# A change to a kernel

A Trainium2 kernel in Tile. Each change is traced through the code before it is run; then its result is given, and at the end why.

## The inputs

From the reference program:

~~~python
D_MODEL = 2048
BATCH = 1
SEQ = 256
DEPTH = 2
N_A_LAYERS = DEPTH // 2
N_B_LAYERS = DEPTH - N_A_LAYERS
GLA_HEADS = 4
GLA_DK = D_MODEL // 2
GLA_DV = D_MODEL
GLA_HK = GLA_DK // GLA_HEADS
GLA_HV = GLA_DV // GLA_HEADS
GATE_RANK = 16
GATE_TAU = 16.0
GLA_CHUNK = 64
GLA_IN = 2 * GLA_DK + 2 * GLA_DV + GATE_RANK
DIFF_HEADS = 8
DIFF_HD = D_MODEL // DIFF_HEADS // 2
Q_BLOCK = 128
LAMBDA_INIT_STD = 0.1
REL_BUCKETS = 32
REL_MAX_EXACT = REL_BUCKETS // 2
REL_MAX_DIST = 128
D_FF = ((8 * D_MODEL // 3 + 255) // 256) * 256
EPS = 1e-6
kernel_name = "yoco_gla_diffattn_hybrid"
_drawn_inputs = setup_inputs
def setup_inputs(seed: int = 0) -> dict:
    key = jax.random.key(seed)
    ks = jax.random.split(key, 24)
    f32 = jnp.float32
    def nrm(k, shape, scale):
        return jax.random.normal(k, shape, f32) * scale
    def gain(k, shape):
        return 1.0 + 0.05 * jax.random.normal(k, shape, f32)
    return {
        "x": nrm(ks[0], (BATCH, SEQ, D_MODEL), 1.0),
        "rel_bias_table": nrm(ks[1], (REL_BUCKETS, DIFF_HEADS), 0.5),
        "kv_norm_g": gain(ks[2], (D_MODEL,)),
        "w_kv": nrm(ks[3], (D_MODEL, 2 * D_MODEL), D_MODEL ** -0.5),
        "gla_w_in": nrm(ks[4], (N_A_LAYERS, D_MODEL, GLA_IN), D_MODEL ** -0.5),
        "gla_w_fgate": nrm(ks[5], (N_A_LAYERS, GATE_RANK, GLA_DK), GATE_RANK ** -0.5),
        "gla_b_fgate": nrm(ks[6], (N_A_LAYERS, GLA_DK), 0.1),
        "gla_norm_g": gain(ks[7], (N_A_LAYERS, GLA_HV)),
        "gla_w_out": nrm(ks[8], (N_A_LAYERS, GLA_DV, D_MODEL), GLA_DV ** -0.5),
        "diff_w_q": nrm(ks[9], (N_B_LAYERS, D_MODEL, D_MODEL), D_MODEL ** -0.5),
        "diff_lam_q1": nrm(ks[10], (N_B_LAYERS, DIFF_HD), LAMBDA_INIT_STD),
        "diff_lam_k1": nrm(ks[11], (N_B_LAYERS, DIFF_HD), LAMBDA_INIT_STD),
        "diff_lam_q2": nrm(ks[12], (N_B_LAYERS, DIFF_HD), LAMBDA_INIT_STD),
        "diff_lam_k2": nrm(ks[13], (N_B_LAYERS, DIFF_HD), LAMBDA_INIT_STD),
        "diff_subln_g": gain(ks[14], (N_B_LAYERS, 2 * DIFF_HD)),
        "diff_w_out": nrm(ks[15], (N_B_LAYERS, D_MODEL, D_MODEL), D_MODEL ** -0.5),
        "pre_mix_g": gain(ks[16], (DEPTH, D_MODEL)),
        "post_mix_g": gain(ks[17], (DEPTH, D_MODEL)),
        "pre_ffn_g": gain(ks[18], (DEPTH, D_MODEL)),
        "post_ffn_g": gain(ks[19], (DEPTH, D_MODEL)),
        "ffn_w_gate_up": nrm(ks[20], (DEPTH, D_MODEL, 2 * D_FF), D_MODEL ** -0.5),
        "ffn_w_down": nrm(ks[21], (DEPTH, D_FF, D_MODEL), D_FF ** -0.5),
    }
def setup_inputs(seed=0):
    import zlib
    import numpy as np
    out = dict(_drawn_inputs(seed))
    spreads = {}
    factors = {}
    for name, (base, spread) in spreads.items():
        noise = np.random.default_rng([zlib.crc32(name.encode()), seed]).standard_normal(out[name].shape)
        drawn = base * np.exp(spread * noise) if base else spread * noise
        out[name] = __import__('jax').numpy.asarray(drawn.astype(out[name].dtype))
    for name, factor in factors.items():
        out[name] = (out[name] * factor).astype(out[name].dtype)
    return out
~~~

## The kernel

This version passes the check below.

~~~python
import math
from contextlib import ExitStack
import numpy as np
import concourse.bass as bass
import concourse.tile as tile
from concourse import mybir
from concourse._compat import with_exitstack
from concourse.masks import make_identity
F32 = mybir.dt.float32
F32R = mybir.dt.float32r
U8 = mybir.dt.uint8
AF = mybir.ActivationFunctionType
ALU = mybir.AluOpType
AX = mybir.AxisListType
P = 128
D = 2048
SEQ = 256
KT = D // P
C = 512
D_FF = 5632
GLA_HEADS = 4
GLA_DK = 1024
GATE_RANK = 16
GATE_TAU = 16.0
CHUNK = 64
DIFF_HEADS = 8
DIFF_HD = 128
REL_BUCKETS = 32
REL_MAX_EXACT = 16
REL_MAX_DIST = 128
EPS = 1e-6
NEG = -1.0e30
LAMBDA_INIT = 0.8 - 0.6 * math.exp(-0.3 * 1)
FF_GROUPS = ((0, 1, 2), (3, 4, 5, 6), (7, 8, 9, 10))
SKEW = 7
CHAIN = (3, 4, 6, 8)
NRAW, NRING = 4, 9
def weight_stream():
    out = []
    def chunk(name, n, ns=8, s0=0):
        out.extend((name, (n, s0 + s)) for s in range(ns))
    def block(name, n):
        out.extend((name, (n, s)) for s in range(2))
    def ffn(i):
        for grp in FF_GROUPS:
            for c in grp:
                chunk(f"w_gu{i}", c)
                chunk(f"w_gu{i}", 11 + c)
            for c in range(4):
                chunk(f"w_d{i}", c, 2 * len(grp), 2 * grp[0])
    chunk("gla_w_r", 0)
    block("gla_w_lr", 0)
    for h in range(GLA_HEADS):
        for name in ("gla_w_k", "gla_w_q"):
            block(name, 2 * h)
            block(name, 2 * h + 1)
    for h in range(GLA_HEADS):
        chunk("gla_w_v", h)
        if h + 1 < GLA_HEADS:
            chunk("gla_w_r", h + 1)
    for c in range(4):
        chunk("gla_w_out", c)
    ffn(0)
    for c in range(4):
        chunk("w_v", c)
    for name in ("w_k", "diff_w_q"):
        for n in range(KT):
            block(name, n)
    for c in range(4):
        chunk("diff_w_out", c)
    ffn(1)
    return out
class Trunk:
    def __init__(self, ctx, tc, t):
        self.ctx, self.tc, self.nc, self.t = ctx, tc, tc.nc, t
        def pool(name, **kw):
            return ctx.enter_context(tc.tile_pool(name=name, bufs=1, **kw))
        self.const = pool("const")
        self.big = pool("big")
        self.ring = pool("ring")
        self.hs = pool("hs")
        self.psum = pool("psum", space=bass.MemoryType.PSUM)
        self.dram = pool("dram", space=bass.MemoryType.DRAM)
        self.n = 0
        self.later = []
        self.stream = weight_stream()
        self.subs = {}
        self.raws = {}
        self.n_dma = self.n_conv = self.n_take = self.n_free = 0
        self.pool_lo = set()
        self.cap = 2
        self.ident = self.const.tile([P, P], F32, tag="ident", name="ident")
    def uid(self, s):
        self.n += 1
        return f"{s}_{self.n}"
    def acc(self):
        return self.psum.tile([P, C], F32, tag="acc", name=self.uid("acc"), bufs=6)
    def tp(self):
        return self.psum.tile([P, 4, P], F32, tag="tp", name=self.uid("tp"), bufs=2)
    def scratch(self):
        return self.hs.tile([P, C], F32, tag="hs", name=self.uid("hs"), bufs=3)
    def stat(self, w=4):
        return self.const.tile([P, w], F32, tag=f"stat{w}", name=self.uid("st"), bufs=8)
    def keep(self, name, w=1):
        return self.const.tile([P, w], F32, tag=name, name=name)
    def whole(self, i, shape, name, dt=F32):
        return self.big.tile(shape, dt, tag=f"big{i}", name=name)
    def pair(self, i, what):
        return tuple(self.whole(2 * i + j, [P, KT, SEQ], f"{what}_{n}", F32R) for j, n in enumerate(("hi", "lo")))
    def defer(self, ticks, fn):
        self.later.append([ticks, fn])
    def tick(self):
        for e in self.later:
            e[0] -= 1
        due = [e for e in self.later if e[0] <= 0]
        self.later = [e for e in self.later if e[0] > 0]
        for e in due:
            e[1]()
    def load(self):
        name, idx = self.stream[self.n_dma]
        raw = self.ring.tile([P, 1024], F32, tag="raw", name=self.uid("raw"), bufs=NRAW)
        self.nc.sync.dma_start(raw, self.t[name][idx])
        self.raws[self.n_dma] = raw
        self.n_dma += 1
    def convert(self):
        nc = self.nc
        n = self.n_conv
        if self.n_dma == n:
            self.load()
        raw = self.raws.pop(n)
        hi = self.ring.tile([P, 1024], F32R, tag="hi", name=self.uid("hi"), bufs=NRING)
        nc.scalar.copy(hi, raw)
        lo = self.ring.tile([P, 1024], F32R, tag="lo", name=self.uid("lo"), bufs=NRING)
        eng = nc.gpsimd if n in self.pool_lo else nc.vector
        eng.tensor_tensor(out=lo, in0=raw, in1=hi.bitcast(F32), op=ALU.subtract)
        self.subs[n] = (hi, lo)
        self.n_conv += 1
    def pump(self):
        n = len(self.stream)
        while self.n_conv < min(n, self.n_free + NRING, self.n_take + self.cap):
            self.convert()
            while self.n_dma < min(n, self.n_conv + NRAW):
                self.load()
    def take(self, name, idx):
        n = self.n_take
        assert self.stream[n] == (name, idx), (self.stream[n], name, idx)
        self.n_take += 1
        self.pump()
        return self.subs.pop(n)
    def free(self):
        self.n_free += 1
        self.pump()
    def mm_act(self, ps, aT, b, s, wp, ns):
        nc = self.nc
        hi, lo = aT
        whi, wlo = wp
        for j in range(2):
            kt = 2 * s + j
            ah = hi[:, kt, b * P : (b + 1) * P]
            al = lo[:, kt, b * P : (b + 1) * P]
            rh = whi[:, j * C : (j + 1) * C]
            rl = wlo[:, j * C : (j + 1) * C]
            nc.tensor.matmul(ps, ah, rh, start=(kt == 0), stop=False)
            nc.tensor.matmul(ps, ah, rl, start=False, stop=False)
            nc.tensor.matmul(ps, al, rh, start=False, stop=(kt == 2 * ns - 1))
    def chunk_act(self, aT, w, n, ns, evac, s0=0, head=0, tail=0, hook=None):
        ps = [self.acc(), self.acc()]
        subs = {}
        for s in range(head):
            subs[s] = self.take(w, (n, s0 + s))
            self.mm_act(ps[0], aT, 0, s, subs[s], ns)
            self.tick()
        for s in range(head):
            self.mm_act(ps[1], aT, 1, s, subs[s], ns)
            self.free()
            self.tick()
        for s in range(head, ns - tail):
            wp = self.take(w, (n, s0 + s))
            for b in range(2):
                self.mm_act(ps[b], aT, b, s, wp, ns)
                if s == ns - 1:
                    evac(b, ps[b])
                if hook:
                    hook(s, b)
                if b:
                    self.free()
                self.tick()
        if not tail:
            return
        for s in range(ns - tail, ns):
            subs[s] = self.take(w, (n, s0 + s))
            self.mm_act(ps[0], aT, 0, s, subs[s], ns)
            self.tick()
        evac(0, ps[0])
        for s in range(ns - tail, ns):
            self.mm_act(ps[1], aT, 1, s, subs[s], ns)
            self.free()
            self.tick()
        evac(1, ps[1])
    def block_w(self, ps, aT, w, n):
        nc = self.nc
        hi, lo = aT
        for s in range(2):
            whi, wlo = self.take(w, (n, s))
            for k in range(8):
                kt = 8 * s + k
                lh = whi[:, k * P : (k + 1) * P]
                ll = wlo[:, k * P : (k + 1) * P]
                nc.tensor.matmul(ps, lh, hi[:, kt, :], start=(kt == 0), stop=False)
                nc.tensor.matmul(ps, lh, lo[:, kt, :], start=False, stop=False)
                nc.tensor.matmul(ps, ll, hi[:, kt, :], start=False, stop=(kt == KT - 1))
                if k == 3:
                    self.tick()
            self.free()
            if s == 0:
                self.tick()
    def split_T(self, dst, kt0, src, b):
        nc = self.nc
        tp = self.tp()
        for j in range(4):
            nc.tensor.transpose(tp[:, j, :], src[:, j * P : (j + 1) * P], self.ident)
        hi = dst[0][:, kt0 : kt0 + 4, b * P : (b + 1) * P]
        lo = dst[1][:, kt0 : kt0 + 4, b * P : (b + 1) * P]
        nc.scalar.copy(hi, tp)
        nc.vector.tensor_tensor(out=lo, in0=tp, in1=hi.bitcast(F32), op=ALU.subtract)
    def rstd(self, ss, n, w, out=None):
        nc = self.nc
        st = self.stat()
        rest = EPS
        if w > 1:
            nc.vector.tensor_reduce(out=st[:, 0:1], in_=ss[:, : w - 1], axis=AX.X, op=ALU.add)
            nc.vector.tensor_scalar(
                out=st[:, 3:4], in0=st[:, 0:1], scalar1=1.0 / n, scalar2=EPS, op0=ALU.mult, op1=ALU.add
            )
            rest = st[:, 3:4]
        nc.vector.tensor_scalar(
            out=st[:, 1:2], in0=ss[:, w - 1 : w], scalar1=1.0 / n, scalar2=rest, op0=ALU.mult, op1=ALU.add
        )
        out = st[:, 2:3] if out is None else out
        nc.gpsimd.tensor_tensor(out=out, in0=st[:, 1:2], in1=self.mhalf, op=ALU.pow)
        return out
    def square(self, src, acc):
        junk = self.hs.tile([P, C], F32, tag="junk", name=self.uid("junk"), bufs=1)
        self.nc.scalar.activation(junk[:, : src.shape[-1]], src, AF.Square, accum_out=acc)
    def gain(self, vec, c):
        g = self.hs.tile([P, C], F32, tag="gain", name=self.uid("gain"), bufs=3)
        self.nc.sync.dma_start(g, vec[:, c * C : (c + 1) * C].partition_broadcast(P))
        return g
    def scaled_T(self, dst, b, c, xc, gi):
        nc = self.nc
        tp = self.tp()
        for j in range(4):
            nc.tensor.transpose(tp[:, j, :], xc[:, j * P : (j + 1) * P], self.ident)
        h = self.scratch().rearrange("p (j t) -> p j t", j=4)
        g = self.gcols[:, gi * KT + 4 * c : gi * KT + 4 * c + 4, None].to_broadcast([P, 4, P])
        nc.vector.tensor_tensor(out=h, in0=tp, in1=g, op=ALU.mult)
        hi = dst[0][:, 4 * c : 4 * c + 4, b * P : (b + 1) * P]
        lo = dst[1][:, 4 * c : 4 * c + 4, b * P : (b + 1) * P]
        nc.scalar.copy(hi, h)
        self.defer(
            1, lambda: nc.vector.tensor_tensor(out=lo, in0=h, in1=hi.bitcast(F32), op=ALU.subtract)
        )
    def x_square(self, ss, b, c):
        self.square(self.x[:, b, c * C : (c + 1) * C], ss[:, c : c + 1])
    def row_rstd(self, rs, name):
        nc = self.nc
        ps = self.tp()
        for b in range(2):
            dg = self.scratch()
            nc.vector.tensor_scalar(out=dg[:, :P], in0=self.ident, scalar1=rs[b], scalar2=None, op0=ALU.mult)
            nc.tensor.matmul(ps[:, b, :], self.ones, dg[:, :P], start=True, stop=True)
        r = self.const.tile([P, SEQ], F32, tag="row_rstd", name=name)
        nc.scalar.copy(r, ps[:, :2, :].rearrange("p b t -> p (b t)"))
        return r
    def add_norm(self, fgs, b, ss):
        nc = self.nc
        rs = self.rstd(ss, D, 4)
        def pieces():
            for c, fg in enumerate(fgs):
                xc = self.x[:, b, c * C : (c + 1) * C]
                nc.vector.scalar_tensor_tensor(out=xc, in0=fg, scalar=rs, in1=xc, op0=ALU.mult, op1=ALU.add)
                yield xc
        return pieces()
    def setup(self):
        nc, t = self.nc, self.t
        const = self.const
        self.x = self.whole(4, [P, 2, D], "x_in")
        self.gcols = const.tile([P, 5 * KT], F32, tag="gcols", name="gcols")
        def load_x(b, c):
            sl = slice(c * C, (c + 1) * C)
            nc.sync.dma_start(self.x[:, b, sl], t["x"][b * P : (b + 1) * P, sl])
        load_x(0, 0)
        nc.sync.dma_start(self.gcols, t["gcols"])
        self.load()
        load_x(1, 0)
        self.load()
        for c in range(1, 4):
            load_x(0, c)
            load_x(1, c)
            if c == 1:
                self.load()
                self.load()
        make_identity(nc, self.ident)
        mh = const.tile([P, 1], F32, tag="mhalf", name="mhalf")
        nc.gpsimd.memset(mh, -0.5)
        self.mhalf = mh
        self.scan_mask = const.tile([P, C], F32, tag="scan_mask", name="scan_mask")
        nc.gpsimd.memset(self.scan_mask, 1.0)
        nc.gpsimd.memset(self.scan_mask.rearrange("p (c t) -> p c t", t=CHUNK)[:, :, 0:1], 0.0)
        self.ones = const.tile([P, P], F32, tag="ones", name="ones")
        nc.gpsimd.memset(self.ones, 1.0)
        tri = self.scratch()[:, :P]
        nc.gpsimd.affine_select(
            out=tri, in_=self.ones, pattern=[[1, P]], compare_op=ALU.is_ge, fill=0.0, base=0, channel_multiplier=-1
        )
        self.tri = const.tile([P, P], U8, tag="tri8", name="tri8")
        nc.vector.tensor_copy(self.tri, tri)
    def setup_diff(self):
        nc, t = self.nc, self.t
        const = self.const
        lv = const.tile([P, 4, P], F32, tag="scan_mask", name="lam_vecs")
        for i, name in enumerate(("q1", "k1", "q2", "k2")):
            nc.sync.dma_start(lv[:, i, :], t["diff_lam_" + name].partition_broadcast(P))
        st = const.tile([P, 8], F32, tag="lamst", name="lam_st")
        junk = self.scratch()[:, :P]
        for i in range(2):
            nc.vector.tensor_tensor(out=junk, in0=lv[:, 2 * i, :], in1=lv[:, 2 * i + 1, :], op=ALU.mult)
            nc.vector.tensor_reduce(out=st[:, i : i + 1], in_=junk, axis=AX.X, op=ALU.add)
        nc.scalar.activation(st[:, 2:4], st[:, 0:2], AF.Exp)
        nc.vector.tensor_tensor(out=st[:, 4:5], in0=st[:, 3:4], in1=st[:, 2:3], op=ALU.subtract)
        nc.vector.tensor_scalar(out=st[:, 5:6], in0=st[:, 4:5], scalar1=-LAMBDA_INIT, scalar2=None, op0=ALU.add)
        self.neg_lam = st[:, 5:6]
        oh = self.scratch()[: REL_BUCKETS + 1, :384]
        nc.sync.dma_start(oh, t["onehot"])
        tab = const.tile([REL_BUCKETS + 1, DIFF_HEADS], F32, tag="tab", name="tab")
        nc.gpsimd.memset(tab, NEG)
        nc.sync.dma_start(tab[:REL_BUCKETS, :], t["rel_bias_table"])
        ps = self.acc()
        nc.tensor.matmul(ps[:DIFF_HEADS, :384], tab, oh, start=True, stop=True)
        rev = self.scratch()
        nc.vector.tensor_copy(rev[:DIFF_HEADS, :384], ps[:DIFF_HEADS, :384])
        self.bias_dram = self.dram.tile([DIFF_HEADS, P, 384], F32, tag="bias", name="bias_dram")
        nc.sync.dma_start(self.bias_dram, rev[:DIFF_HEADS, None, :384].to_broadcast([DIFF_HEADS, P, 384]))
        g = self.scratch()[:, :SEQ]
        nc.sync.dma_start(g, t["diff_subln_g"].partition_broadcast(P))
        self.subg = const.tile([P, SEQ], F32, tag="subg", name="subg")
        nc.vector.tensor_scalar(out=self.subg, in0=g, scalar1=1.0 - LAMBDA_INIT, scalar2=None, op0=ALU.mult)
    def gla_decays(self, e, decs, glr, h):
        nc = self.nc
        zp = self.acc()
        for j in range(2):
            m = 2 * h + j
            nc.tensor.matmul(
                zp[:, j * SEQ : (j + 1) * SEQ], self.wf[:, m * P : (m + 1) * P], glr, start=True, stop=True
            )
        t1, t2 = self.scratch(), self.scratch()
        for j in range(2):
            bias = self.bf[:, 2 * h + j : 2 * h + j + 1]
            sl = slice(j * SEQ, (j + 1) * SEQ)
            nc.scalar.activation(t1[:, sl], zp[:, sl], AF.Abs, bias=bias)
            nc.vector.tensor_scalar(
                out=t2[:, sl], in0=zp[:, sl], scalar1=bias, scalar2=0.0, op0=ALU.add, op1=ALU.min
            )
        nc.scalar.activation(t1, t1, AF.Exp, scale=-1.0)
        nc.scalar.activation(t1, t1, AF.Ln, bias=1.0)
        self.defer(4, lambda: self.gla_decays_2(e, decs, h, t1, t2))
    def gla_decays_2(self, e, decs, h, t1, t2):
        nc = self.nc
        nc.vector.tensor_tensor(out=t2, in0=t2, in1=t1, op=ALU.subtract)
        nc.vector.tensor_tensor_scan(
            out=t1, data0=self.scan_mask, data1=t2, initial=0.0, op0=ALU.mult, op1=ALU.add
        )
        bc = t1.rearrange("p (c t) -> p c t", t=CHUNK)
        nc.vector.tensor_tensor(
            out=t2.rearrange("p (c t) -> p c t", t=CHUNK),
            in0=bc[:, :, CHUNK - 1 : CHUNK].to_broadcast([P, 8, CHUNK]),
            in1=bc,
            op=ALU.subtract,
        )
        decs[h] = self.const.tile([P, 8], F32, tag="dec", name=f"dec{h}", bufs=2)
        self.defer(2, lambda: self.gla_decays_3(e, decs[h], t1, t2))
    def gla_decays_3(self, e, dec, t1, t2):
        nc = self.nc
        for i, (src, sc) in enumerate(((t1, 1.0), (t1, -1.0), (t2, 1.0))):
            nc.scalar.activation(e[:, i, :], src, AF.Exp, scale=sc / GATE_TAU)
        nc.gpsimd.tensor_copy(dec, e[:, 0, :].rearrange("p (c t) -> p c t", t=CHUNK)[:, :, CHUNK - 1])
        r = self.row_r[:, None, :].to_broadcast([P, 2, SEQ])
        for i in (1, 2, 0):
            ei = e[:, i, :].rearrange("p (j t) -> p j t", j=2)
            nc.gpsimd.tensor_tensor(out=ei, in0=ei, in1=r, op=ALU.mult)
    def gla_k(self, e, dec, kp, ki, kc, kx):
        nc = self.nc
        dec = dec.rearrange("p (j c) -> p j c", j=2)
        def v4(a):
            return a.rearrange("p (g e t) -> p g e t", g=4, e=2)
        kif, kcf = ki.rearrange("p j t -> p (j t)"), kc.rearrange("p j t -> p (j t)")
        nc.vector.tensor_tensor(out=kif, in0=kp, in1=e[:, 1, :], op=ALU.mult)
        nc.vector.tensor_tensor(
            out=v4(kcf)[:, :, 0, :], in0=v4(kp)[:, :, 0, :], in1=v4(e[:, 2, :])[:, :, 0, :], op=ALU.mult
        )
        nc.scalar.copy(v4(kcf)[:, :, 1, :], v4(kif)[:, :, 1, :])
        kp3 = kp.rearrange("p (j t) -> p j t", j=2)
        e3 = e[:, 2, :].rearrange("p (j t) -> p j t", j=2)
        nc.vector.tensor_tensor(
            out=kx[:, :, CHUNK:], in0=kp3[:, :, CHUNK:P], in1=e3[:, :, CHUNK:P], op=ALU.mult
        )
        for j in range(2):
            nc.vector.tensor_scalar(
                out=kx[:, j, :CHUNK], in0=kc[:, j, :CHUNK], scalar1=dec[:, j, 1:2], scalar2=None, op0=ALU.mult
            )
    def gla_q(self, e, dec, qp, qd, qx):
        nc = self.nc
        dec = dec.rearrange("p (j c) -> p j c", j=2)
        nc.vector.scalar_tensor_tensor(
            out=qd.rearrange("p j t -> p (j t)"), in0=qp, scalar=1.0 / 16.0, in1=e[:, 0, :],
            op0=ALU.mult, op1=ALU.mult,
        )
        nc.scalar.copy(qx[:, :, :CHUNK], qd[:, :, P : P + CHUNK])
        for j in range(2):
            nc.vector.tensor_scalar(
                out=qx[:, j, CHUNK:], in0=qd[:, j, P + CHUNK :], scalar1=dec[:, j, 2:3], scalar2=None, op0=ALU.mult
            )
    def gla_att(self, at, ki, kc, qd, kx, qx):
        nc = self.nc
        for b in range(2):
            sl = slice(b * P, (b + 1) * P)
            ap = self.acc()
            for i, kk in enumerate((ki, kc)):
                for j in range(2):
                    nc.tensor.matmul(
                        ap[:, i * P : (i + 1) * P], kk[:, j, sl], qd[:, j, sl], start=(j == 0), stop=(j == 1)
                    )
            nc.gpsimd.memset(at[:, b, :], 0.0)
            for i in range(2):
                cs = slice(i * CHUNK, (i + 1) * CHUNK)
                nc.vector.copy_predicated(
                    at[:, b, cs], self.tri[:, cs], ap[:, i * (P + CHUNK) : i * (P + CHUNK) + CHUNK]
                )
        xp = self.acc()
        for j in range(2):
            nc.tensor.matmul(xp[:, :P], kx[:, j, :], qx[:, j, :], start=(j == 0), stop=(j == 1))
        nc.scalar.copy(at[:, 2, :], xp[:, :P])
    def gla(self, gp, hT, rs):
        nc, t = self.nc, self.t
        self.wf = gp.tile([GATE_RANK, GLA_DK], F32, tag="wf", name="wf")
        self.bf = gp.tile([P, 8], F32, tag="bf", name="bf")
        gn = gp.tile([P, C], F32, tag="gnorm", name="gnorm")
        s5 = self.whole(5, [P, 8, C], "gla_vr")
        s2 = self.whole(2, [P, 8, C], "gla_exps")
        s3 = self.whole(3, [P, 8, C], "gla_qk")
        def r_chunk(h, hook=None):
            sr = s5[:, 2 * (h % 2) : 2 * (h % 2) + 2, :]
            def gated(b, ps):
                nc.scalar.activation(sr[:, b, :], ps, AF.Silu, scale=rs[b])
                nc.vector.tensor_tensor(out=sr[:, b, :], in0=sr[:, b, :], in1=gn, op=ALU.mult)
            def evac(b, ps):
                self.defer(1 if h else 3, lambda: gated(b, ps))
            self.chunk_act(hT, "gla_w_r", h, 8, evac, hook=hook)
            return sr
        ss = [self.stat(), self.stat()]
        def first_x(s, b):
            c = s // 2
            if s % 2 == 0:
                if c < 3:
                    self.scaled_T(hT, b, c + 1, self.x[:, b, (c + 1) * C : (c + 2) * C], 0)
            else:
                self.x_square(ss[b], b, c)
            if s == 7 and b:
                self.cap = len(self.stream)
                rs.extend(self.rstd(ss[b], D, 4, self.keep(f"rs_mix0_{b}")) for b in range(2))
                nc.sync.dma_start(self.wf, t["gla_w_fgate"])
                nc.sync.dma_start(self.bf, t["gla_b_fgate"])
                nc.sync.dma_start(gn, t["gla_norm_g"].partition_broadcast(P))
        for b in range(2):
            self.scaled_T(hT, b, 0, self.x[:, b, :C], 0)
            self.tick()
        srs = [r_chunk(0, first_x)]
        self.defer(3, lambda: setattr(self, "row_r", self.row_rstd(rs, "row_rstd_mix0")))
        gps = self.acc()
        self.block_w(gps[:, :SEQ], hT, "gla_w_lr", 0)
        glr = s3[:GATE_RANK, 5, :SEQ]
        nc.vector.tensor_tensor(
            out=glr, in0=gps[:GATE_RANK, :SEQ], in1=self.row_r[:GATE_RANK, :], op=ALU.mult
        )
        exps = [s2[:, 3 * i : 3 * i + 3, :] for i in range(2)]
        def two(i, n):
            return s3[:, i, : 2 * n].rearrange("p (j t) -> p j t", j=2)
        ki, kc, qd, kx, qx = two(0, SEQ), two(1, SEQ), two(2, SEQ), two(3, P), two(4, P)
        ats = [gp.tile([P, 3, P], F32, tag=f"at{h}", name=f"at{h}") for h in range(GLA_HEADS)]
        decs = {}
        def decays(h):
            self.gla_decays(exps[h % 2], decs, glr, h)
        self.defer(2, lambda: decays(0))
        self.tick()
        for h in range(GLA_HEADS):
            e = exps[h % 2]
            kp = self.acc()
            for j in range(2):
                self.block_w(kp[:, j * SEQ : (j + 1) * SEQ], hT, "gla_w_k", 2 * h + j)
                if j == 0:
                    self.tick()
            self.defer(1 if h else 7, lambda e=e, h=h, kp=kp: self.gla_k(e, decs[h], kp, ki, kc, kx))
            if h + 1 < GLA_HEADS:
                self.defer(2, lambda h=h: decays(h + 1))
            self.tick()
            qp = self.acc()
            for j in range(2):
                self.block_w(qp[:, j * SEQ : (j + 1) * SEQ], hT, "gla_w_q", 2 * h + j)
                if j == 0:
                    self.tick()
            self.gla_q(e, decs[h], qp, qd, qx)
            self.defer(4, lambda h=h: self.gla_att(ats[h], ki, kc, qd, kx, qx))
            self.tick()
        oT = []
        for h in range(GLA_HEADS):
            v = s5[:, 4:6, :]
            def evac(b, ps):
                nc.scalar.activation(v[:, b, :], ps, AF.Identity, scale=rs[b])
            self.chunk_act(hT, "gla_w_v", h, 8, evac)
            if h == 0:
                oT.append(self.pair(1, "gla_oT"))
            def att_v(h=h):
                os = []
                for b in range(2):
                    o = self.acc()
                    if b == 0:
                        nc.tensor.matmul(o, ats[h][:, 0, :], v[:, 0, :], start=True, stop=True)
                    else:
                        nc.tensor.matmul(o, ats[h][:, 2, :], v[:, 0, :], start=True, stop=False)
                        nc.tensor.matmul(o, ats[h][:, 1, :], v[:, 1, :], start=False, stop=True)
                    ss = self.stat()
                    self.square(o, ss[:, 0:1])
                    os.append((o, ss))
                def normed():
                    for b, (o, ss) in enumerate(os):
                        nc.vector.scalar_tensor_tensor(
                            out=s5[:, 6 + b, :], in0=o, scalar=self.rstd(ss, C, 1), in1=srs[h][:, b, :],
                            op0=ALU.mult, op1=ALU.mult,
                        )
                self.defer(2, normed)
            def out_T(h=h):
                for b in range(2):
                    self.split_T(oT[0], 4 * h, s5[:, 6 + b, :], b)
            self.defer(2, att_v)
            self.defer(6, out_T)
            if h + 1 < GLA_HEADS:
                srs.append(r_chunk(h + 1))
        return oT[0]
    def proj_out(self, aT, w, post, after, name):
        nc = self.nc
        ss = [self.stat(), self.stat()]
        f = []
        for c in range(4):
            g = self.gain(post, c)
            def evac(b, ps):
                if not f:
                    f.append(self.whole(5, [P, 2, D], name))
                nc.vector.tensor_tensor(out=f[0][:, b, c * C : (c + 1) * C], in0=ps, in1=g, op=ALU.mult)
                self.square(ps, ss[b][:, c : c + 1])
                if c == 3:
                    after(b, self.add_norm([f[0][:, b, i * C : (i + 1) * C] for i in range(4)], b, ss[b]))
            self.chunk_act(aT, w, c, 8, evac, tail=SKEW if c == 3 else 0)
    def ffn(self, fp, hT, rs, gi, wgu, wd, post, after, name):
        nc = self.nc
        f = self.whole(5, [P, 2, D], name)
        ss = [self.stat(), self.stat()]
        for gidx, grp in enumerate(FF_GROUPS):
            gT = self.pair(gi, f"{name}_gT{gidx}")
            for i, c in enumerate(grp):
                sg = fp.tile([P, 2, C], F32, tag="sg", name=self.uid("sg"), bufs=2)
                def evac_gate(b, ps):
                    nc.scalar.activation(sg[:, b, :], ps, AF.Silu, scale=rs[b])
                def evac_up(b, ps):
                    nc.vector.scalar_tensor_tensor(
                        out=sg[:, b, :], in0=ps, scalar=rs[b], in1=sg[:, b, :], op0=ALU.mult, op1=ALU.mult
                    )
                first = gidx == 0 and i == 0
                self.chunk_act(hT, wgu, c, 8, evac_gate, head=SKEW if first else 0)
                self.chunk_act(hT, wgu, 11 + c, 8, evac_up)
                def gate_T(sg=sg, gT=gT, i=i):
                    for b in range(2):
                        self.split_T(gT, 4 * i, sg[:, b, :], b)
                self.defer(3, gate_T)
            last = gidx == len(FF_GROUPS) - 1
            for c in range(4):
                g = self.gain(post, c) if last else None
                def evac(b, ps):
                    fc = f[:, b, c * C : (c + 1) * C]
                    if gidx == 0:
                        nc.scalar.copy(fc, ps)
                        return
                    nc.vector.tensor_tensor(out=fc, in0=ps, in1=fc, op=ALU.add)
                    if last:
                        self.square(fc, ss[b][:, c : c + 1])
                        fg = fp.tile([P, C], F32, tag="fg", name=self.uid("fg"), bufs=2) if c == 3 else fc
                        nc.vector.tensor_tensor(out=fg, in0=fc, in1=g, op=ALU.mult)
                        if c == 3:
                            fgs = [f[:, b, i * C : (i + 1) * C] for i in range(3)] + [fg]
                            after(b, self.add_norm(fgs, b, ss[b]))
                self.chunk_act(
                    gT, wd, c, 2 * len(grp), evac, s0=2 * grp[0], tail=SKEW if last and c == 3 else 0
                )
    def diff_stages(self, dp, oT, q, kT, v, h):
        nc = self.nc
        ctx = {}
        bias = dp.tile([P, SEQ], F32, tag="bias", name=f"bias{h}", bufs=2)
        src = self.bias_dram[h]
        nc.sync.dma_start(bias, bass.AP(tensor=src.tensor, offset=src.offset + 127, ap=[[383, P], [1, SEQ]]))
        def scores():
            ctx["s"] = []
            for b in range(2):
                n = P * (b + 1)
                sp = self.acc()
                sp3 = sp[:, : 2 * n].rearrange("p (m k) -> p m k", m=2)
                for m in range(2):
                    nc.tensor.matmul(
                        sp3[:, m, :], q[:, m, b * P : (b + 1) * P], kT[:, 2 * h + m, :n], start=True, stop=True
                    )
                s = dp.tile([P, 2, n], F32, tag=f"s{b}", name=f"s{h}_{b}")
                nc.vector.tensor_tensor(
                    out=s, in0=sp3, in1=bias[:, None, SEQ - n :].to_broadcast([P, 2, n]), op=ALU.add
                )
                st = self.stat(8)
                nc.vector.tensor_reduce(out=st[:, 0:2], in_=s, axis=AX.X, op=ALU.max, negate=True)
                for m in range(2):
                    nc.scalar.activation(
                        s[:, m, :], s[:, m, :], AF.Exp, bias=st[:, m : m + 1], accum_out=st[:, 2 + m : 3 + m]
                    )
                ctx["s"].append((s, st))
        def combine():
            for s, st in ctx["s"]:
                nc.vector.reciprocal(st[:, 4:6], st[:, 2:4])
                nc.vector.tensor_tensor(out=st[:, 6:7], in0=st[:, 5:6], in1=self.neg_lam, op=ALU.mult)
                nc.vector.tensor_scalar(
                    out=s[:, 1, :], in0=s[:, 1, :], scalar1=st[:, 6:7], scalar2=None, op0=ALU.mult
                )
                nc.vector.scalar_tensor_tensor(
                    out=s[:, 0, :], in0=s[:, 0, :], scalar=st[:, 4:5], in1=s[:, 1, :], op0=ALU.mult, op1=ALU.add
                )
        def a_T():
            tpa = self.tp()
            for b, (s, _) in enumerate(ctx["s"]):
                for kb in range(b + 1):
                    nc.tensor.transpose(tpa[:, b + kb, :], s[:, 0, kb * P : (kb + 1) * P], self.ident)
            ctx["aT"] = dp.tile([P, 3, P], F32, tag="aT", name=f"aT{h}")
            nc.scalar.copy(ctx["aT"], tpa[:, :3, :])
        def att_v():
            ctx["o"] = []
            for b in range(2):
                o = self.acc()
                for kb in range(b + 1):
                    nc.tensor.matmul(
                        o[:, :SEQ], ctx["aT"][:, b + kb, :], v[:, kb, h * SEQ : (h + 1) * SEQ],
                        start=(kb == 0), stop=(kb == b),
                    )
                ss = self.stat()
                self.square(o[:, :SEQ], ss[:, 0:1])
                ctx["o"].append((o, ss))
        def normed():
            ctx["og"] = []
            for b, (o, ss) in enumerate(ctx["o"]):
                og = dp.tile([P, SEQ], F32, tag=f"og{b}", name=f"og{h}_{b}")
                nc.vector.scalar_tensor_tensor(
                    out=og, in0=o[:, :SEQ], scalar=self.rstd(ss, SEQ, 1), in1=self.subg, op0=ALU.mult, op1=ALU.mult
                )
                ctx["og"].append(og)
        def out_T():
            tpo = self.tp()
            for b in range(2):
                for j in range(2):
                    nc.tensor.transpose(tpo[:, 2 * j + b, :], ctx["og"][b][:, j * P : (j + 1) * P], self.ident)
            hi, lo = oT[0][:, 2 * h : 2 * h + 2, :], oT[1][:, 2 * h : 2 * h + 2, :]
            tpo2 = tpo.rearrange("p (j b) t -> p j (b t)", j=2)
            nc.scalar.copy(hi, tpo2)
            nc.vector.tensor_tensor(out=lo, in0=tpo2, in1=hi.bitcast(F32), op=ALU.subtract)
        for subs, fn in ((2, scores), (4, combine), (7, a_T), (8, att_v), (10, normed), (11, out_T)):
            self.defer(subs, fn)
    def norm_to(self, dst, gi, rs, name):
        def after(b, xs):
            xc = []
            ss = self.stat()
            for c in range(4):
                self.defer(1 + c // 2, lambda: xc.append(next(xs)))
                self.defer(CHAIN[c], lambda c=c: self.scaled_T(dst, b, c, xc[c], gi))
                self.defer(11 + c // 2, lambda c=c: self.x_square(ss, b, c))
            self.defer(13, lambda: rs.append(self.rstd(ss, D, 4, self.keep(f"{name}{b}"))))
        return after
    def run(self):
        nc, tc, t = self.nc, self.tc, self.t
        self.setup()
        self.pool_lo.update(range(1, 8, 2))
        for name in ("w_gu0", "w_v", "w_gu1"):
            i = self.stream.index((name, (0, 0)))
            self.pool_lo.update(range(i + 1, i + SKEW, 2))
        hT = self.pair(0, "h_mix0")
        rs = []
        with tc.tile_pool(name="gla", bufs=1) as gp:
            oT = self.gla(gp, hT, rs)
            hT = self.pair(0, "h_ffn0")
            rs = []
            self.proj_out(
                oT, "gla_w_out", t["post_mix_g"][0:1],
                self.norm_to(hT, 1, rs, "rs_ffn0_"), "f_mix0",
            )
        x_dram = self.dram.tile([2, P, D], F32, tag="x_dram", name="x_dram")
        hkv, rs_kv = [], []
        with tc.tile_pool(name="ffn0", bufs=1) as fp:
            def after(b, xs):
                if b == 0:
                    hkv.append(self.pair(0, "h_kv"))
                    self.norm_kv = self.norm_to(hkv[0], 2, rs_kv, "rs_kv_")
                self.norm_kv(b, xs)
                self.defer(4, lambda: nc.sync.dma_start(x_dram[b], self.x[:, b, :]))
            self.ffn(fp, hT, rs, 1, "w_gu0", "w_d0", t["post_ffn_g"][0:1], after, "f_ffn0")
        with tc.tile_pool(name="diff", bufs=1) as dp:
            v = self.whole(5, [P, 2, D], "v_sh")
            hq = self.pair(1, "h_q")
            xq = {}
            def q_load(b, c):
                xq[b, c] = dp.tile([P, C], F32, tag="xq", name=f"xq{b}{c}", bufs=2)
                nc.sync.dma_start(xq[b, c], x_dram[b, :, c * C : (c + 1) * C])
            def q_norm(b, c):
                self.scaled_T(hq, b, c, xq[b, c], 3)
            for c in range(4):
                def evac(b, ps):
                    nc.scalar.activation(v[:, b, c * C : (c + 1) * C], ps, AF.Identity, scale=rs_kv[b])
                self.chunk_act(hkv[0], "w_v", c, 8, evac, head=SKEW if c == 0 else 0)
                if c == 0:
                    self.setup_diff()
                    for i in range(8):
                        self.defer(1 + 4 * i, lambda i=i: q_load(i // 4, i % 4))
                        self.defer(8 + 4 * i, lambda i=i: q_norm(i // 4, i % 4))
            kT = self.whole(4, [P, KT, SEQ], "k_sh")
            row = self.row_rstd(rs_kv, "row_rstd_kv")
            for i in range(KT // 2):
                kp = self.acc()
                for j in range(2):
                    self.block_w(kp[:, j * SEQ : (j + 1) * SEQ], hkv[0], "w_k", 2 * i + j)
                    if j == 0:
                        self.tick()
                nc.vector.tensor_tensor(
                    out=kT[:, 2 * i : 2 * i + 2, :], in0=kp.rearrange("p (j t) -> p j t", j=2),
                    in1=row[:, None, :].to_broadcast([P, 2, SEQ]), op=ALU.mult,
                )
                self.tick()
            oT = self.pair(0, "diff_oT")
            for h in range(DIFF_HEADS):
                qp = self.acc()
                for j in range(2):
                    self.block_w(qp[:, j * SEQ : (j + 1) * SEQ], hq, "diff_w_q", 2 * h + j)
                    if j == 0:
                        self.tick()
                q = dp.tile([P, 2, SEQ], F32, tag="q", name=f"q{h}", bufs=2)
                nc.vector.scalar_tensor_tensor(
                    out=q, in0=qp.rearrange("p (j t) -> p j t", j=2), scalar=DIFF_HD ** -0.5,
                    in1=row[:, None, :].to_broadcast([P, 2, SEQ]), op0=ALU.mult, op1=ALU.mult,
                )
                self.diff_stages(dp, oT, q, kT, v, h)
                self.tick()
            hT = self.pair(1, "h_ffn1")
            rs = []
            def load_x():
                self.x = self.whole(4, [P, 2, D], "x_mid")
                for b in range(2):
                    nc.sync.dma_start(self.x[:, b, :], x_dram[b])
            self.defer(32, load_x)
            self.proj_out(
                oT, "diff_w_out", t["post_mix_g"][1:2],
                self.norm_to(hT, 4, rs, "rs_ffn1_"), "f_mix1",
            )
        with tc.tile_pool(name="ffn1", bufs=1) as fp:
            def store(b, xs):
                for c, xc in enumerate(xs):
                    nc.sync.dma_start(t["out"][b * P : (b + 1) * P, c * C : (c + 1) * C], xc)
            self.ffn(fp, hT, rs, 0, "w_gu1", "w_d1", t["post_ffn_g"][1:2], store, "f_ffn1")
@with_exitstack
def yoco_trunk(ctx: ExitStack, tc: tile.TileContext, tensors):
    trunk = Trunk(ctx, tc, tensors)
    with tc.manual_schedule():
        trunk.run()
def _act(w):
    k, n = w.shape
    return w.reshape(k // 256, 2, P, n // C, C).transpose(3, 0, 2, 1, 4).reshape(n // C, k // 256, P, 1024)
def _wst(w):
    k, n = w.shape
    return w.reshape(2, 8, P, n // P, P).transpose(3, 0, 2, 1, 4).reshape(n // P, 2, P, 1024)
def _onehot():
    dist = 255 - np.arange(384)
    n = np.maximum(dist, 1).astype(np.float32)
    large = REL_MAX_EXACT + (
        np.log(n / REL_MAX_EXACT) / math.log(REL_MAX_DIST / REL_MAX_EXACT) * (REL_BUCKETS - REL_MAX_EXACT)
    ).astype(np.int32)
    bucket = np.where(dist < REL_MAX_EXACT, dist, np.minimum(large, REL_BUCKETS - 1))
    bucket = np.where(dist < 0, REL_BUCKETS, bucket)
    return (np.arange(REL_BUCKETS + 1)[:, None] == bucket[None, :]).astype(np.float32)
def _layout(inp):
    a = {k: np.asarray(v) for k, v in inp.items()}
    wi = a["gla_w_in"][0]
    lr = np.concatenate([wi[:, 6144:6160], np.zeros((D, P - GATE_RANK), wi.dtype)], axis=1)
    row = lambda v: v.reshape(-1, v.shape[-1])
    return {
        "x": a["x"][0],
        "gcols": np.concatenate(
            [
                v.reshape(KT, P).T
                for v in (a["pre_mix_g"][0], a["pre_ffn_g"][0], a["kv_norm_g"], a["pre_mix_g"][1], a["pre_ffn_g"][1])
            ],
            axis=1,
        ),
        "rel_bias_table": a["rel_bias_table"],
        "onehot": _onehot(),
        "w_k": _wst(a["w_kv"][:, :D]),
        "w_v": _act(a["w_kv"][:, D:]),
        "gla_w_q": _wst(wi[:, :1024]),
        "gla_w_k": _wst(wi[:, 1024:2048]),
        "gla_w_v": _act(wi[:, 2048:4096]),
        "gla_w_r": _act(wi[:, 4096:6144]),
        "gla_w_lr": _wst(lr),
        "gla_w_fgate": a["gla_w_fgate"][0],
        "gla_b_fgate": a["gla_b_fgate"][0].reshape(8, P).T,
        "gla_norm_g": row(a["gla_norm_g"]),
        "gla_w_out": _act(a["gla_w_out"][0]),
        "diff_w_q": _wst(a["diff_w_q"][0]),
        "diff_lam_q1": row(a["diff_lam_q1"]),
        "diff_lam_k1": row(a["diff_lam_k1"]),
        "diff_lam_q2": row(a["diff_lam_q2"]),
        "diff_lam_k2": row(a["diff_lam_k2"]),
        "diff_subln_g": row(a["diff_subln_g"]),
        "diff_w_out": _act(a["diff_w_out"][0]),
        "post_mix_g": a["post_mix_g"],
        "post_ffn_g": a["post_ffn_g"],
        "w_gu0": _act(a["ffn_w_gate_up"][0]),
        "w_gu1": _act(a["ffn_w_gate_up"][1]),
        "w_d0": _act(a["ffn_w_down"][0]),
        "w_d1": _act(a["ffn_w_down"][1]),
    }
def kernel(**inputs):
    import concourse.bacc as _bacc
    import concourse.tile as _tile
    from concourse.bass_utils import run_bass_kernel_spmd as _run
    nc = _bacc.Bacc("TRN2", target_bir_lowering=False, num_devices=1, dynamic_dma_scratch_size=1024)
    arrays, tensors = {}, {}
    for name, a in _layout(inputs).items():
        a = np.ascontiguousarray(a)
        arrays[f"in_{name}_dram"] = a
        tensors[name] = nc.dram_tensor(
            f"in_{name}_dram", a.shape, mybir.dt.from_np(a.dtype), kind="ExternalInput"
        ).ap()
    tensors["out"] = nc.dram_tensor("out_0_dram", (SEQ, D), F32, kind="ExternalOutput").ap()
    with _tile.TileContext(nc) as tc:
        yoco_trunk(tc, tensors)
    r = _run(nc, [arrays], core_ids=[0])
    return r.results[0]["out_0_dram"].reshape(1, SEQ, D)
~~~

## The check

Each version is built for the chip and then run in the instruction-level simulator with its race detector on. The run must end, and the outputs must be finite and agree with the reference within bounds. A version can fail by a data race, a semaphore race, a deadlock, NaN or inf, wrong values, a read of memory that it has not written, or a refusal by the build. The simulator fills memory that was never written with NaN and refuses most reads of bytes that still belong to an earlier tile. Tile gives a tile its slot at its first write; tiles of one tag take their slots in the order in which the code first writes them, while other ready work may be reordered; a deadlock over slots is found when the kernel is built. The race detector takes semaphore waits and drains, with what follows from them, as order. Queue order serves between TensorE's matmuls and transposes, except in the row-tile case below; on another engine it does not order a compute instruction's write after an earlier compute instruction's read, whatever the distance. It also counts as data races, when nothing orders them, two engines on one PSUM bank and 32-partition quadrant, reads included; two matmuls from different row tiles of one tiling mode into one bank and quadrant; and two Pool instructions in which different Q7 cores both read or both write the same 16 partitions, the cores being counted from each operand's start partition. A wait on an engine's compute instruction covers its earlier compute instructions. Most reads of SBUF or PSUM bytes last written under another tensor's name are refused, padding included.

## Change 1, to the kernel above

~~~diff
--- before.py
+++ after.py
@@ -149,6 +149,7 @@
         return self.subs.pop(n)
     def free(self):
         self.n_free += 1
+        self.cap += self.n_free >= 8
         self.pump()
     def mm_act(self, ps, aT, b, s, wp, ns):
         nc = self.nc
@@ -363,7 +364,7 @@
             )
         nc.scalar.activation(t1, t1, AF.Exp, scale=-1.0)
         nc.scalar.activation(t1, t1, AF.Ln, bias=1.0)
-        self.defer(4, lambda: self.gla_decays_2(e, decs, h, t1, t2))
+        self.defer(5, lambda: self.gla_decays_2(e, decs, h, t1, t2))
     def gla_decays_2(self, e, decs, h, t1, t2):
         nc = self.nc
         nc.vector.tensor_tensor(out=t2, in0=t2, in1=t1, op=ALU.subtract)
@@ -465,8 +466,6 @@
                     self.scaled_T(hT, b, c + 1, self.x[:, b, (c + 1) * C : (c + 2) * C], 0)
             else:
                 self.x_square(ss[b], b, c)
-            if s == 7 and b:
-                self.cap = len(self.stream)
                 rs.extend(self.rstd(ss[b], D, 4, self.keep(f"rs_mix0_{b}")) for b in range(2))
                 nc.sync.dma_start(self.wf, t["gla_w_fgate"])
                 nc.sync.dma_start(self.bf, t["gla_b_fgate"])
@@ -499,9 +498,9 @@
                 self.block_w(kp[:, j * SEQ : (j + 1) * SEQ], hT, "gla_w_k", 2 * h + j)
                 if j == 0:
                     self.tick()
-            self.defer(1 if h else 7, lambda e=e, h=h, kp=kp: self.gla_k(e, decs[h], kp, ki, kc, kx))
+            self.defer(2 if h else 6, lambda e=e, h=h, kp=kp: self.gla_k(e, decs[h], kp, ki, kc, kx))
             if h + 1 < GLA_HEADS:
-                self.defer(2, lambda h=h: decays(h + 1))
+                self.defer(6, lambda h=h: decays(h + 1))
             self.tick()
             qp = self.acc()
             for j in range(2):
@@ -509,7 +508,7 @@
                 if j == 0:
                     self.tick()
             self.gla_q(e, decs[h], qp, qd, qx)
-            self.defer(4, lambda h=h: self.gla_att(ats[h], ki, kc, qd, kx, qx))
+            self.defer(5, lambda h=h: self.gla_att(ats[h], ki, kc, qd, kx, qx))
             self.tick()
         oT = []
         for h in range(GLA_HEADS):
@@ -537,12 +536,12 @@
                             out=s5[:, 6 + b, :], in0=o, scalar=self.rstd(ss, C, 1), in1=srs[h][:, b, :],
                             op0=ALU.mult, op1=ALU.mult,
                         )
-                self.defer(2, normed)
+                self.defer(3, normed)
             def out_T(h=h):
                 for b in range(2):
                     self.split_T(oT[0], 4 * h, s5[:, 6 + b, :], b)
-            self.defer(2, att_v)
-            self.defer(6, out_T)
+            self.defer(4, att_v)
+            self.defer(9, out_T)
             if h + 1 < GLA_HEADS:
                 srs.append(r_chunk(h + 1))
         return oT[0]
@@ -673,7 +672,7 @@
             tpo2 = tpo.rearrange("p (j b) t -> p j (b t)", j=2)
             nc.scalar.copy(hi, tpo2)
             nc.vector.tensor_tensor(out=lo, in0=tpo2, in1=hi.bitcast(F32), op=ALU.subtract)
-        for subs, fn in ((2, scores), (4, combine), (7, a_T), (8, att_v), (10, normed), (11, out_T)):
+        for subs, fn in ((3, scores), (6, combine), (9, a_T), (11, att_v), (13, normed), (14, out_T)):
             self.defer(subs, fn)
     def norm_to(self, dst, gi, rs, name):
         def after(b, xs):
~~~

### Trace

1. The diff, hunk by hunk.
- `free`: adds `self.cap += self.n_free >= 8`, which touches how far `pump` converts ahead (tags `raw`, `hi`, `lo`).
- `gla_decays`: `gla_decays_2` moves from 4 to 5 ticks (scratch t1, t2, `decs`).
- `first_x`: the lines `if s == 7 and b:` and `self.cap = len(self.stream)` go. The `rs.extend` line and three DMAs keep their indentation (stat4 tiles `ss`, tags `rs_mix0_0`, `rs_mix0_1`, tiles wf, bf, gn).
- `gla_k` goes from 1/7 to 2/6, `decays(h + 1)` from 2 to 6, and `gla_att` from 4 to 5.
- `normed` 2 to 3, `att_v` 2 to 4, `out_T` 6 to 9.
- The diff stages become 3, 6, 9, 11, 13, 14.

2. The cap. `pump` converts while `n_conv < min(n, n_free + NRING, n_take + cap)`. Cap starts at 2 and grows by 1 per free from the eighth on. `take` raises `n_take` before `pump`, so with cap 2 subtile n is converted when it is taken. For `head=7` the chunk holds 7 subtiles and the ring bound is `n_free + 9`. That bound still admits 7 takes. A smaller cap delays conversions and the raw loads that follow them. No slot is exceeded.

3. Decay timing for h=0. `defer(2, decays(0))` is followed by one tick, so decays(0) runs at the first tick of the k blocks; call it tick 1. Each `block_w` gives 3 ticks, and a pair with its middle tick gives 7. `gla_decays_2` runs at tick 6 and writes `decs[0]` into the dict, and `gla_decays_3` at tick 8. `gla_k` is deferred 6 after tick 7 and runs at tick 13. The q pair ends at tick 15, and then `gla_q(e, decs[h], ...)` runs directly. The order decays, k, q holds.

4. Decay timing for h=1. `decays(1)` runs at tick 13, its second part at 18 and third at 20. The k pair of h=1 occupies 17 to 23, and `gla_k` runs at tick 25, after 20. `gla_att` of h=0 runs at tick 20 and reads ki, kc, qd, kx, qx. The next writer of ki is tick 25, and that of qd comes after tick 31. Does any consumer get traced after its operand is overwritten? No: 20 precedes both.

5. The v section. `att_v` is at 4, `normed` at 4+3=7, `out_T` at 9. For h<3 an r chunk of 16 ticks follows, so the next `v` evacuation comes later. For h=3, `proj_out` follows: subtile s=6 reads kt 12 and 13 after 12 ticks, and the transposes for kt 12 to 15 are traced at tick 9. Written before read.

6. The diff stages. A head takes 8 ticks. `s0`/`s1` are written at tick 3 and again at 11; their last reader `a_T` is at 9. `aT` is written at 9 and 17 and read at 11. `og` is written at 13 and read at 14. For the last head, one tick passes before `proj_out`, whose s=7 (kt 14, 15) begins after 14 more; `out_T` needs 13 more. At tick 11 the `acc` tiles are one qp, two o and two sp, 5 of 6. This closes.

7. Now `first_x`. With the `if` line gone, the text reads:
`else:` / `self.x_square(ss[b], b, c)` / `rs.extend(...)` / the three `dma_start`s, all at one indentation. So the block belongs to the `else`, run at every odd s for b = 0 and 1: 8 times rather than once. It is not a syntax error.

8. First run, s=1, b=0 (c=0). `x_square(ss[0], 0, 0)` writes only `ss[0][:, 0:1]`. Then the generator calls `rstd(ss[0], D, 4, ...)`. With w=4, `tensor_reduce(in_=ss[:, : w - 1])` reads columns 0 to 2, and `in0=ss[:, w - 1 : w]` reads column 3. Who wrote columns 1, 2 and 3? `x_square` for c=1 is at s=3, c=2 at s=5, c=3 at s=7. Nothing has written them. The generator's next item is `rstd(ss[1], ...)`. The first write of any byte of `ss[1]` is at s=1, b=1, one hook call later. This tile has no write at all, hence no slot yet. Could anything else initialise it? `stat` only calls `tile`, and `setup` writes no stat4 tile. The read of unwritten memory stands, on every schedule.

9. Second effect: `self.keep("rs_mix0_0")` makes a fresh tile each time in a tag with one slot. `rs[0]` and `rs[1]` stay those of the first call, since `extend` appends. The pair of s=1, b=1 must take the slots, while `gated` and the v evacuation later read `rs[b]` of the first pair. The later write waits for a release that depends on readers issued after it, and under `manual_schedule` Pool's later `lo` conversions (subtiles 5 and 7) stay behind that write, so the matmuls that feed those readers wait too: a slot deadlock, second in program order. The repeated loads of wf, bf and gn write the same data and nothing reads them in between.

10. Ranking. The read of `ss[0]` columns 1 to 3 and of all of `ss[1]` comes at hook call s=1, b=0; the slot cycle needs the call after it. Both are certain. The printed lines do not show whether the builder reports slots before reads, so a deadlock is the rival label. The forecast is a read of memory that was never written, at the first `rstd` in `first_x`.

Verdict before the run: it reads memory that it has not written, or goes out of bounds (chance of passing: 2 in 100).

### Result

The version deadlocked.

~~~text
DeadlockException: Deadlock detected!
Tile rs_mix0_0_227 (needed by I-232, InstTensorTensor from kernel.py::241) is waiting for a slot of tag 'rs_mix0_0' (without tag= or offset=, a tile's tag is its name) of pool 'const' (bufs=1); all of that tag's slots are held by rs_mix0_0_204.
Tile raw_45_282 (needed by I-283, InstDMACopy from kernel.py::122) is waiting for a slot of tag 'raw' of pool 'ring' (bufs=4); all of that tag's slots are held by raw_19_152, raw_22_158, raw_29_194, raw_38_246.
If the tiles on a line above must be live at the same time, raise bufs= for their tag or give some of them another tag.
  line 849, in kernel: with _tile.TileContext(nc) as tc:
~~~

## Trying a fix

Step 9 found it: rs_mix0_0_227 waits for the single slot that rs_mix0_0_204 holds for later readers of `rs[0]`. The set-off is the deletion of `if s == 7 and b:`. Restoring that guard also cures step 8's early reads; the raw_45_282 line is likely a consequence.

~~~diff
--- before.py
+++ after.py
@@ -467,4 +467,5 @@
             else:
                 self.x_square(ss[b], b, c)
+            if s == 7 and b:
                 rs.extend(self.rstd(ss[b], D, 4, self.keep(f"rs_mix0_{b}")) for b in range(2))
                 nc.sync.dma_start(self.wf, t["gla_w_fgate"])
~~~

The guarded block runs once, after all eight `x_square` calls, so each `rs_mix0` tag has one tile and `rstd` reads written columns. The gradual cap in `free` and every new delay stay. A fault hidden in those delays is the risk. Recounted, `gla_k` follows `gla_decays_3`, `out_T` precedes its readers by at least one tick, and at most five of six `acc` slots are held. A pass is likely. Chance of passing: 92 in 100.

The patched version passed the check.

The run confirms that the build completes and the check passes with the guard restored and the retained hunks together; no hunk was tested alone, and the patched version was not run on a chip. The recount of at most five `acc` tiles is false. Three ticks after the stages of the last diff head are deferred, `proj_out` holds two, `att_v` of the head before makes two and `scores` of the last head makes two, which is six of six and still fits. The patch cures the fault. It adds no order beyond the single call of the version before the change. It keeps the gradual cap and every new delay, and gives up only the removal of the condition.

## Why change 1 failed

The rule comes from the check text: a tile takes its slot at its first write. By `bufs=1` in `pool`, a `keep` tag has one slot, so a second tile must wait until the first has had its last reader. Before the change, `if s == 7 and b:` made one call, hence one tile per tag, after all four `x_square` columns of both `ss` tiles had been written.

On a chip. The build stops while the instructions are being ordered, so no program exists and nothing reaches a chip.

The trace in hindsight. Step 9 traced the cycle correctly. Step 10 went wrong: it ranked the unwritten read of step 8 first because hook call `s=1, b=0` precedes `s=1, b=1`, and so took program order for the order in which faults are found. The check text states that a deadlock over slots is found when the kernel is built, whereas the simulator, which needs a finished program, is what meets unwritten memory. That settled the label before the run.

Step 8's read of `ss[0]` columns 1 to 3 and of all of `ss[1]` follows from the code, but the build stopped before it could run. The patched version does not have it.

Step 2 has a false sentence: with cap 2, `take` of subtile n raises `n_take` to n + 1, so `pump` converts up to subtile n + 2. From the third subtile on, each is therefore converted two takes before its own, not when it is taken. The forecast does not rest on it. Step 6 has another: its count of 5 of 6 `acc` tiles at tick 11 does not hold for `h = 6`, where the two `ps` tiles of `proj_out` stand in place of the one `qp` and the count is 6 of 6. All six slots are then used and none is exceeded.

To carry over. When a deleted condition lets its body fall into a loop branch, count how often each tile of a one-slot tag is newly made while the first is still to be read. If a build-time slot deadlock and a simulated bad read both follow, forecast the deadlock.
